# A change to a kernel

A Trainium2 kernel in Tile. Each change is traced through the code before it is run; then its result is given, and at the end why.

## The inputs

From the reference program:

~~~python
D_MODEL = 1024
BATCH = 1
SEQ = 1024
DEPTH = 1
ATTN_HEADS = 8
HEAD_DIM = 64
ATTN_WIDTH = ATTN_HEADS * HEAD_DIM
CONV_WIDTH = D_MODEL - ATTN_WIDTH
CONV_KERNEL = 31
D_FF = 2816
FFN_KERNEL = 3
BLOCK_Q = 128
IN_WIDTH = 3 * ATTN_WIDTH + 2 * CONV_WIDTH
EPS = 1e-6
kernel_name = "hybrid_stickbreak_conformer_convffn"
_drawn_inputs = setup_inputs
def setup_inputs(seed: int = 0) -> dict:
    key = jax.random.key(seed)
    ks = jax.random.split(key, 16)
    f32 = jnp.float32
    out_scale = (2.0 * DEPTH) ** -0.5
    def nrm(k, shape, s):
        return jax.random.normal(k, shape, f32) * s
    return {
        "x": jax.random.normal(ks[0], (BATCH, SEQ, D_MODEL), f32),
        "norm1_g": 1.0 + nrm(ks[1], (DEPTH, D_MODEL), 0.02),
        "w_in": nrm(ks[2], (DEPTH, D_MODEL, IN_WIDTH), D_MODEL ** -0.5),
        "q_norm_g": 1.0 + nrm(ks[3], (DEPTH, HEAD_DIM), 0.02),
        "k_norm_g": 1.0 + nrm(ks[4], (DEPTH, HEAD_DIM), 0.02),
        "conv_dw_w": nrm(ks[5], (DEPTH, CONV_KERNEL, CONV_WIDTH), CONV_KERNEL ** -0.5),
        "conv_dw_b": nrm(ks[6], (DEPTH, CONV_WIDTH), 0.01),
        "conv_ln_g": 1.0 + nrm(ks[7], (DEPTH, CONV_WIDTH), 0.02),
        "conv_ln_b": nrm(ks[8], (DEPTH, CONV_WIDTH), 0.01),
        "w_out": nrm(ks[9], (DEPTH, D_MODEL, D_MODEL), D_MODEL ** -0.5 * out_scale),
        "norm2_g": 1.0 + nrm(ks[10], (DEPTH, D_MODEL), 0.02),
        "w_up": nrm(ks[11], (DEPTH, D_MODEL, 2 * D_FF), D_MODEL ** -0.5),
        "ffn_dw_w": nrm(ks[12], (DEPTH, FFN_KERNEL, D_FF), FFN_KERNEL ** -0.5),
        "ffn_dw_b": nrm(ks[13], (DEPTH, D_FF), 0.01),
        "w_down": nrm(ks[14], (DEPTH, D_FF, D_MODEL), D_FF ** -0.5 * out_scale),
    }
def setup_inputs(seed=0):
    import zlib
    import numpy as np
    out = dict(_drawn_inputs(seed))
    spreads = {}
    factors = {'norm1_g': 5.309,
     'q_norm_g': 8.0,
     'k_norm_g': 8.0,
     'conv_dw_b': 8.0,
     'conv_ln_g': 22.666,
     'conv_ln_b': 46.503,
     'norm2_g': 5.506,
     'ffn_dw_b': 32.201}
    for name, (base, spread) in spreads.items():
        noise = np.random.default_rng([zlib.crc32(name.encode()), seed]).standard_normal(out[name].shape)
        drawn = base * np.exp(spread * noise) if base else spread * noise
        out[name] = __import__('jax').numpy.asarray(drawn.astype(out[name].dtype))
    for name, factor in factors.items():
        out[name] = (out[name] * factor).astype(out[name].dtype)
    return out
~~~

## The kernel

This version passes the check below. Parts that the changes do not touch are left out, as marked.

~~~python
from contextlib import ExitStack
import concourse.bass as bass
import concourse.tile as tile
from concourse import mybir
from concourse._compat import with_exitstack
from concourse.masks import make_identity
F32 = mybir.dt.float32
F32R = mybir.dt.float32r
BF16 = mybir.dt.bfloat16
AF = mybir.ActivationFunctionType
ALU = mybir.AluOpType
AX = mybir.AxisListType
PSUM = bass.MemoryType.PSUM
P = 128
S = 1024
D = 1024
NT = S // P
ND = D // P
H = 8
DH = 64
CW = 512
KC = 31
# ... lines 23 to 49 left out
        self.in_turn, self.given, self.taken = in_turn, {}, {}
        self.free = {name: [(0.0, i) for i in range(n)] for name, n in slots.items()}
        self.ops, self.tokens = [], []
    def token(self, name, free=False):
        t = Plan.Token(name)
        if name in self.in_turn and not free:
            t.turn = self.given.get(name, 0)
            self.given[name] = t.turn + 1
        self.tokens.append(t)
        return t
    def held(self, name, index):
        t = Plan.Token(name)
        t.index = index
# ... lines 63 to 65 left out
    def add(self, cost, *args):
        if not isinstance(cost, dict):
            cost, args = {cost: args[0]}, (lambda eng, f=args[1]: f(),) + args[2:]
        op = Plan.Op()
        op.cost, op.emit, op.key = cost, args[0], args[1]
        op.after = list(args[2]) if len(args) > 2 else []
        op.takes = list(args[3]) if len(args) > 3 else []
        op.end, op.engine, op.n, op.kb = None, None, len(self.ops), 512
        self.ops.append(op)
        return op
# ... lines 76 to 90 left out
        at = {e: busy.get(e, 0.0) for e in ("PE", "ACT", "DVE", "POOL", "SP")}
# ... lines 92 to 105 left out
        low = 0
# ... lines 107 to 176 left out
):
# ... lines 178 to 186 left out
    def f32(ap):
        return ap.bitcast(F32)
    cst = ctx.enter_context(tc.tile_pool(name="cst", bufs=1))
    ps_ctx = ExitStack()
    ps_ = ps_ctx.enter_context(tc.tile_pool(name="ps", bufs=1, space=PSUM, reuse_waits="tile"))
    def bank(token, shape, name, dt=F32):
        return ps_.tile(shape, dt, tag=f"{token.name}{token.index}", name=name)
    dram = ctx.enter_context(tc.tile_pool(name="dram", bufs=1, space=bass.MemoryType.DRAM))
    x_part = [dram.tile([P, D], F32, tag=f"xp{t}", name=f"x_part{t}") for t in range(NT)]
    conv_d = [dram.tile([P, 2, ND // 2, S // 2], F32, tag=f"conv{n}", name=f"conv_d{n}") for n in range(2)]
    x2_d = [dram.tile([P, D], F32, tag=f"x2{t}", name=f"x2_d{t}") for t in range(NT)]
    act_d = [dram.tile([P, S], F32, tag=f"act{f}", name=f"act_d{f}") for f in range(NF)]
    def const(shape, dt, name):
        return cst.tile(shape, dt, tag=name, name=name)
    const([P, 8], F32, "pad")
# ... lines 202 to 209 stand in the diff
    ident_r = const([P, P], F32R, "ident_r")
    nc.vector.tensor_copy(ident_r, made)
    ident = f32(ident_r)
    zero_b = const([P, P], BF16, "zero_b")
    nc.vector.memset(zero_b, 0.0)
# ... lines 215 to 220 left out
    at, n_rows = {}, 0
    for name, size in sizes:
        at[name] = n_rows
# ... lines 224 to 232 left out
        nc.gpsimd.tensor_scalar(dst, sums, scale, EPS, op0=ALU.mult, op1=ALU.add)
# ... lines 234 to 237 left out
    def mm3(ps, a_hi, a_lo, b_hi, b_lo, first, last):
        nc.tensor.matmul(ps, a_hi, b_hi, start=first, stop=False)
        nc.tensor.matmul(ps, a_hi, b_lo, start=False, stop=False)
        nc.tensor.matmul(ps, a_lo, b_hi, start=False, stop=last)
    HS = S // 2
    junk = const([P, DH], F32, "junk")
    qkv_ctx = ExitStack()
    qkvp = qkv_ctx.enter_context(tc.tile_pool(name="qkvp", bufs=1, reuse_waits="tile"))
# ... lines 246 to 254 left out
    hp0 = in_ctx.enter_context(tc.tile_pool(name="hp0", bufs=1, side="right", reuse_waits="tile"))
    hp = hp_ctx.enter_context(tc.tile_pool(name="hp", bufs=1, side="right", reuse_waits="tile"))
    cp = conv_ctx.enter_context(tc.tile_pool(name="cp", bufs=1, side="right", reuse_waits="tile"))
    n_whl, n_raw_of = [0], [0]
    def whl(shape, dt, name, index=None):
# ... lines 260 to 263 left out
    def raw(shape, dt, name, index=None):
# ... lines 265 to 268 left out
    def wide(token, shape, name, dt=F32):
# ... lines 270 to 274 left out
    for i in range(8):
        wp.tile([P, D], F32, tag=f"whl{i}", name=f"whl_first{i}")
    for i in range(4):
        convp.tile([P, S], F32, tag=f"co{i}", name=f"co_first{i}")
    for i in range(4):
        cp.tile([P, KC - 1 + S], F32, tag=f"pad{i}", name=f"pad_first{i}")
    def squares(token, name):
        return cp.tile([P, 512], F32, tag=f"squares{token.index}", name=name)
    h_hi, h_lo = [], []
# ... lines 284 to 296 stand in the diff
    def part_of(big_tile, i, words):
        return big_tile[:, i * words:(i + 1) * words]
    def in_order(start_at):
        last = {}
        for ins in nc.cur_bb.bb.instructions[start_at:]:
            if ins.engine in ORDERED:
                if ins.engine in last:
                    tc.add_manual_dep(ins, last[ins.engine].name, mybir.DependencyInfo(
# ... lines 305 to 308 left out
    for i in range(16):
        nc.tensor.matmul(idle, ident_b, zero_b.unsqueeze(1).to_broadcast([P, 4, P]), start=True, stop=True)
    done, big, nbs, ones_of, qkv = {}, {}, [None] * 4, [], {}
# ... lines 312 to 314 left out
        return op
    def norm_in(t, x, at_):
        xt = xs[t // 2][:, t % 2, :]
# ... lines 318 to 324 stand in the diff
        r.users += [c]
        h_ready[t] = []
        for i in range(2):
            s = plan.token("s")
            def turn(i=i, s=s):
                d["pt", i] = bank(s, [P, 4, P], f"hT{t}_{i}")
                for k in range(4):
                    nc.tensor.transpose(d["pt", i][:, k, :], xt[:, (4 * i + k) * P:(4 * i + k + 1) * P], ident)
# ... lines 333 to 335 left out
            e = add("DVE", 690, lambda i=i, where=where: nc.vector.tensor_tensor(
                h_lo[t // 4][where], d["pt", i], f32(h_hi[t // 4][where]), op=ALU.subtract), T(at_ + 1), [b])
# ... lines 338 to 341 left out
    def weights(name, srcs, shape, at_, key=None):
        d, room = {}, plan.token("wt")
        room.only = (2, 3) if name.startswith("glu") and key is not None else (0, 1)
# ... lines 345 to 349 left out
        def high():
            d["hi"], d["lo"] = [whl([P] + shape, F32R, f"{part}_{name}", r.index) for part, r in zip(("hi", "lo"), d["rooms"])]
            nc.scalar.copy(d["hi"], d["raw"])
        x = add("SP", 3500, load, T(at_ - LEAD_LOAD) if key is None else key, [], [room])
        a = add("ACT", 1060, high, T(at_ - LEAD_W), [x], d["rooms"])
        b = add({"DVE": 1300, "POOL": 2450}, lambda eng: (nc.vector if eng == "DVE" else nc.gpsimd).tensor_tensor(
            d["lo"], d["raw"], f32(d["hi"]), op=ALU.subtract), T(at_ - LEAD_W + 0.5), [a])
# ... lines 357 to 359 left out
    def project_weights(part, blk, at_, keys_=(None, None)):
# ... lines 361 to 367 left out
            d["sq"], d["rs"] = [small.tile([P, 8], F32, tag=f"{tag}8_{r.index}", name=f"{tag}_{name}") for tag in ("sq", "rs")]
# ... lines 369 to 381 left out
    def project(part, blk, ws, pairs, ats):
        done.setdefault((part, blk), [])
        for pair, at_ in zip(pairs, ats):
# ... lines 385 to 389 left out
                    def products(i=i, kk=kk, tok=tok, d=d, o=o, n=n, pair=pair):
                        if (part, blk) not in qkv:
                            qkv[part, blk] = qkvp.tile([P, NT, 256], F32, tag=f"{part}{blk}", name=f"{part}{blk}")
                        if i == kk == 0:
                            d["ps"] = bank(o, [P, 2, 256], f"{part}{blk}_{pair}")
                        w = ws[kk]
                        for k in range(4 * kk, 4 * kk + 4):
                            mm3(d["ps"][:, i, :], h_hi[n][:, k, tok], h_lo[n][:, k, tok], w["hi"][:, k % 4, :], w["lo"][:, k % 4, :],
                                k == 0, k == ND - 1)
# ... lines 399 to 403 left out
            def dst(d=d, pair=pair):
                return qkv[part, blk][:, 2 * pair:2 * pair + 2, :]
            if part == "v":
                a = add({"ACT": 590, "DVE": 690}, lambda eng, d=d, dst=dst: (nc.scalar.copy if eng == "ACT" else nc.vector.tensor_copy)(
                    dst(), d["ps"]), T(at_ + 6), [m])
                o.users += [a]
                done[part, blk] += [a]
                continue
            done[part, blk].append(normalized(f"{part}{blk}_{pair}", d, o, m, lambda dst=dst: dst().rearrange("p t c -> p (t c)"), at_ + 6))
    HALF = (KC - 1) // 2
    NE = HALF + HS
    conv_done, co, co_tokens = [], {}, [plan.token("wt", free=True) for c in range(3)]
# ... lines 416 to 425 stand in the diff
    def glu(c, ws, ats, conv_at, conv_to):
        nbt, d = plan.token("nb"), {}
        bodies = []
        def clear():
            d["pad"] = cp.tile([P, KC - 1 + S], F32, tag=f"pad{nbt.index}", name=f"cpad{c}").rearrange("p (e t) -> p e t", e=2)
            nc.gpsimd.memset(d["pad"][:, :, :HALF], 0.0)
        first = add("POOL", 150, clear, T(ats[0]), [], [nbt])
        for n, at_ in zip(range(2), ats):
            gate = None
            for j, part in enumerate("ba"):
                o, m = plan.token("o"), None
                e = {}
                for k in range(ND):
                    def products(k=k, part=part, o=o, e=e, n=n):
                        if k == 0:
                            e["ps"] = bank(o, [P, 512], f"glu_{part}{c}_{n}")
                        hi, lo = ws[part]["hi"], ws[part]["lo"]
                        mm3(e["ps"], hi[:, k, :], lo[:, k, :], h_hi[n][:, k, :], h_lo[n][:, k, :], k == 0, k == ND - 1)
# ... lines 444 to 456 left out
                    f = add("DVE", 690, lambda e=e, body=body, apart=apart: nc.vector.tensor_tensor(body(), apart(), body(), op=ALU.mult), T(at_ + 11), [m, gate])
                    bodies.append(f)
                o.users += [f]
        xsum, cacc, za, zb = [plan.token(name) for name in ("xsum", "cacc", "z", "z")]
        def both_sums(eng):
            d["xs"], d["c"] = scratch(xsum, NE), scratch(cacc, HS)
            (nc.gpsimd if eng == "POOL" else nc.vector).tensor_tensor(d["xs"], d["pad"][:, 0, :], d["pad"][:, 1, :], op=ALU.add)
        def key(i, of):
            return T(conv_at + (conv_to - conv_at) * i / of)
        last = add({"POOL": 1360, "DVE": 700}, both_sums, key(0, 1), bodies + norm_done + params_ready, [xsum, cacc])
# ... lines 467 to 497 left out
            last = add("POOL", 1310, lambda e=e: nc.gpsimd.tensor_tensor(d["c"], d["c"], e["t"], op=ALU.add), key(m, 16), [x, last])
# ... lines 499 to 507 left out
        e1 = add("DVE", 760, lambda: nc.vector.tensor_tensor(d["c"], d["c"], d["a"], op=ALU.subtract), key(1, 1), [last, a, b])
        e2 = add("DVE", 760, lambda: nc.vector.tensor_tensor(out_view()[:, 0, :], d["a"], out_view()[:, 0, :], op=ALU.add), key(1, 1), [first, b, e1])
        e3 = add("DVE", 760, lambda: nc.vector.tensor_tensor(out_view()[:, 1, :], d["c"], d["b"], op=ALU.subtract), key(1, 1), [e1, e2])
# ... lines 511 to 517 left out
    conv_normed, conv_stored = [], [[], []]
    def conv_norm(n, at_):
        half = slice(n * HS, (n + 1) * HS)
        d, normed = {}, []
        for t in range(4):
            s, r = plan.token("s"), plan.token("ln")
            def turn(t=t, s=s):
                d["pt", t] = bank(s, [P, 512], f"ln{n}_{t}")
                for c in range(4):
                    nc.tensor.transpose(d["pt", t][:, c * P:(c + 1) * P], co[c][:, n * HS + t * P:n * HS + (t + 1) * P], ident)
            def stats(t=t, r=r):
                st, d["mv", t], d["rs", t] = [small.tile([P, m], F32, tag=f"{tag}{r.index}", name=f"{tag}{n}_{t}") for tag, m in (("st", 6), ("mv", 2), ("lr", 1))]
# ... lines 530 to 536 stand in the diff
            b = add("DVE", 800, stats, k, [a], [r])
            c = add("POOL", 1450, lambda t=t: rstd(d["rs", t], d["mv", t][:, 1:2], 1.0), k, [b])
            f = add("DVE", 690, normal, k, [c] + conv_normed)
# ... lines 540 to 542 left out
        turned = []
        for c in range(4):
            s, r = plan.token("s"), plan.token("squares")
# ... lines 546 to 552 stand in the diff
            def dst(c=c):
                return co[c][:, half]
            def parts(c=c):
                return [d[part, c // 2][:, c % 2, :] for part in ("hi", "lo")]
            if c % 2 == 0:
                two = [plan.token("nb", free=True) for _ in range(2)]
                stores = []
            def high(c=c, parts=parts, dst=dst, two=two):
                if c % 2 == 0:
                    for part, token in zip(("hi", "lo"), two):
                        d[part, c // 2] = cp.tile([P, KC - 1 + S], F32R, tag=f"pad{token.index}", name=f"conv_{part}{n}_{c}")[:, :S].rearrange(
                            "p (c t) -> p c t", c=2)
                        nbs[token.index] = None
                nc.scalar.copy(parts()[0], dst())
# ... lines 567 to 570 left out
            m = add("POOL", 1310, lambda c=c, dst=dst: nc.gpsimd.tensor_tensor(dst(), dst(), d["gate", c], op=ALU.mult), k, [f])
# ... lines 572 to 575 left out
            e = add({"DVE": 690, "POOL": 1310}, lambda eng, parts=parts, dst=dst: (nc.vector if eng == "DVE" else nc.gpsimd).tensor_tensor(
                parts()[1], dst(), f32(parts()[0]), op=ALU.subtract), k, [h])
# ... lines 578 to 608 left out
        for which, cols, n in (("a", cols_a, n_rows), ("b", cols_b, KC * NC)):
# ... lines 610 to 612 left out
                nc.tensor.transpose(d["pt"][:, :n], rows[which][:n, :], ident[:n, :n])
            a = add("PE", 120, turn, T(30), [x], [s])
            b = add("DVE", 250, lambda cols=cols, n=n, d=d: nc.vector.tensor_copy(cols[:, :n], d["pt"][:, :n]), T(30), [a])
# ... lines 616 to 644 left out
    for part, blk, at_, pairs in (("k", 0, 124, (0, 1, 2, 3)), ("q", 0, 147, (0, 1, 2, 3)), ("v", 1, 170, (2, 3, 0, 1))):
# ... lines 646 to 649 left out
        tok = slice((t % 4) * P, (t % 4 + 1) * P)
        for k in range(ND):
            def products(k=k):
                if k == 0:
                    d["ps"] = bank(o, [P, 512], f"qk{t}")
                if "both" not in qkv:
                    qkv["both"] = both = qkvp.tile([P, NT, 512], F32, tag="qk1", name="qk1")
                    qkv["q", 1], qkv["k", 1] = both[:, :, :256], both[:, :, 256:]
                hi, lo = [w_qk[k // 2][part].rearrange("p k b c -> p k (b c)") for part in ("hi", "lo")]
                mm3(d["ps"], h_hi[t // 4][:, k, tok], h_lo[t // 4][:, k, tok], hi[:, k % 2, :], lo[:, k % 2, :], k == 0, k == ND - 1)
# ... lines 660 to 671 left out
        words = bank(one_token, [P, S // 2], "one")
# ... lines 673 to 681 left out
    def queries_keys(t):
        tok = slice((t % 4) * P, (t % 4 + 1) * P)
# ... lines 684 to 689 left out
            def products(k=k):
                if k == 0:
                    d["ps"] = bank(o, [P, 512], f"qk{t}")
                hi, lo = [w_qk[k // 2][part].rearrange("p k b c -> p k (b c)") for part in ("hi", "lo")]
                mm3(d["ps"], h_hi[0][:, k, tok], h_lo[0][:, k, tok], hi[:, k % 2, :], lo[:, k % 2, :], k == 0, k == ND - 1)
# ... lines 695 to 698 left out
        room = plan.token("squares")
        def square():
            d["sq"], d["rs"] = [small.tile([P, 8], F32, tag=f"{tag}8_{room.index}_", name=f"{tag}_qk{t}") for tag in ("sq", "rs")]
# ... lines 702 to 709 left out
        b = add("DVE", 620, lambda: nc.vector.tensor_reduce(d["sq"], d["squares"].rearrange("p (h d) -> p h d", d=DH), axis=AX.X, op=ALU.add),
                key(0.5), [a])
        c = add("POOL", 1900, lambda: rstd(d["rs"], d["sq"], 1.0 / DH), key(0.5), [b])
        e = add("DVE", 750, scale, key(0.5), [c])
        room.users += [b]
# ... lines 715 to 718 left out
    early, late = {}, {}
    base = 0.0
    def late_room():
# ... lines 722 to 727 stand in the diff
        return big[name]
    def unit(h):
        blk = h // 4
        ready = list(qk_done.values()) if blk else done["k", 0]
        kst, khl = plan.token("kst"), plan.token("khl") if h else plan.token("nb", free=True)
        stage = {}
        def staged():
            if h:
                stage["k"] = part_of(kept("keys"), 0, S)
# ... lines 737 to 740 left out
        def split_op(part, dst, e, key, after, token):
            d = {}
            def high(eng):
                d["t"] = dst().rearrange("p (t a d) -> p t a d", a=2, d=DH)
                d["src"] = qkv[part, blk][:, :, (h % 4) * DH:(h % 4 + 1) * DH]
                if eng == "ACT":
                    nc.scalar.copy(d["t"][:, :, e, :], d["src"])
                else:
                    nc.gpsimd.tensor_scalar(d["t"][:, :, e, :], d["src"], 1.0, 0.0, op0=ALU.mult, op1=ALU.add)
            def low():
                nc.gpsimd.tensor_tensor(d["t"][:, :, 1 - e, :], d["src"], f32(d["t"][:, :, e, :]), op=ALU.subtract)
# ... lines 752 to 755 left out
        for i in range(2):
# ... lines 757 to 761 left out
                    nc.tensor.transpose(d["pt"][:, j * P:(j + 1) * P], keys[:, (4 * i + j) * P:(4 * i + j + 1) * P], ident_r)
            def out_of(eng, i=i, d=d):
                copy = nc.scalar.copy if eng == "ACT" else nc.vector.tensor_copy
# ... lines 765 to 770 left out
        vst = plan.token("vst")
        v2 = split_op("v", lambda: part_of(kept("rest"), vst.index, S), h % 2, base - 1.5, k2 + done["v", blk] + second_used, vst)
        if not blk:
            early["v"], early["all"] = v2, v2 + k2
        return kst, k_ready, vst, v2
    for h, half in [(h, half) for h in range(H) for half in range(2)]:
        blk, c0, e = h // 4, (h % 4) * DH, h % 2
        mine = slice(c0, c0 + DH)
        if half == 0:
            kst, k_ready, vst, v2 = unit(h)
# ... lines 781 to 787 stand in the diff
        def turn(d=d, h=h, half=half, s=s):
            d["pt"] = bank(s, [P, 512], f"qT{h}_{half}")
            for i in range(4):
                nc.tensor.transpose(d["pt"][:, i * P:(i + 1) * P], d["twice"][:, i, :, :].rearrange("p a d -> p (a d)"), ident)
        def q_high(d=d, room=room):
            d["ql"], d["qh"] = part_of(kept("rest"), 4 + room.index, 512), part_of(kept("keys"), 6 + room.index, 512)
# ... lines 794 to 799 stand in the diff
        q_ready = add("DVE", 740, q_low, base - 2.4, [b])
        qd.users += [x, a]
        s.users += [b, q_ready]
        if not blk:
            early["all"] = early["all"] + [x]
        q = d
        i = base
        for g in (2 * half, 2 * half + 1):
            ws = []
            for u in range(2):
# ... lines 810 to 844 left out
                def scan(d=d, o=o, w=w):
                    nb = d["nb"]
                    rev = nb[:, S - 1:o - 1:-1] if o else nb[:, S - 1::-1]
                    nc.vector.tensor_tensor_scan(rev, rev, ones_of[0][:, :w], 0.0, op0=ALU.mult, op1=ALU.add)
                def times(d=d, o=o, w=w):
                    nc.gpsimd.tensor_tensor(d["wt"][:, :w], d["wt"][:, :w], d["nb"][:, o + 1:S + 1], op=ALU.mult)
                a = add("DVE", 130 + 2.1 * w, scan, i - AHEAD_SCAN + 0.3 * u, ones)
                b = add("POOL", 310 + 1.5 * w, times, i - AHEAD_SCAN + 0.3 * u, [a] + twos)
                nbt.users += [b]
                ws.append((b, d, wtt))
            last = None
# ... lines 856 to 896 stand in the diff
                vst.users += [last]
                for _, _, wtt in ws:
# ... lines 899 to 910 stand in the diff
            i += 0.4 * (g + 1)
        base = i
    C0, C1 = CONV_FROM, CONV_TO
    w_conv, halves, ys, wd = {}, {}, {}, {}
    w_ready, m_made = [], []
    def w_out_rows(k):
        room = plan.token("whl")
        def load():
            if not wd:
                for part, pool in (("hh0", hp0), ("hl0", hp)):
                    wd[part] = pool.tile([P, 4 * S], F32R, tag=part, name=f"w_{part}")
# ... lines 922 to 926 left out
        b = add("DVE", 1300, lambda: nc.vector.tensor_tensor(w_conv[k][1], wd[k], f32(w_conv[k][0]), op=ALU.subtract), C0 + W_SHIFT + 0.1 * k, [a])
        room.users += [x, a, b]
        w_ready.append(b)
    def conv_half(n, k0, k1):
        def key(x):
            return k0 + (k1 - k0) * x
        for t in range(4 * n, 4 * n + 4):
# ... lines 934 to 948 left out
            for nn in range(2):
                o, r, m = plan.token("o"), plan.token("squares"), None
                cols = slice(nn * 512, (nn + 1) * 512)
                for kk in range(4):
                    def products(nn=nn, kk=kk, t=t, d=d, cols=cols, o=o):
                        if kk == 0:
                            d["ps", nn] = bank(o, [P, 512], f"op{t}_{nn}")
                        mm3(d["ps", nn], d["m"][:, 0, kk, :], d["m"][:, 1, kk, :], w_conv[kk][0][:, cols], w_conv[kk][1][:, cols], kk == 0, kk == 3)
# ... lines 957 to 963 left out
                c = add("ACT", 600, out_of, k(nn / 2 + 0.5), [m], [r])
                f = add("POOL", 1290, summed, k(nn / 2 + 0.5), [c, xl])
# ... lines 966 to 969 left out
            xr.users += [st]
    for k in range(4):
        w_out_rows(k)
    for n in range(2):
        conv_half(n, C0 + n * (C1 - C0) / 2, C0 + (n + 1) * (C1 - C0) / 2)
    B, w_attn = {}, {}
    def pair_tile(room, name):
        return qkvp.tile([P, 2, D], F32R, tag=("k0", "q0")[room.index], name=name)
    def w_attn_rows(k):
        room, rooms = plan.token("pair"), [plan.token("whl") for _ in range(2)]
        d = {}
        def load():
            d["raw"] = f32(pair_tile(room, f"rawo{k}"))[:, 0, :]
            nc.sync.dma_start(d["raw"], w_out[k * P:(k + 1) * P, :])
        def high():
            w_attn[k] = [whl([P, D], F32R, f"{part}o{k}", r.index) for part, r in zip(("hi", "lo"), rooms)]
            nc.scalar.copy(w_attn[k][0], d["raw"])
        key = WA_FROM + 0.2 * k
        x = add("SP", 4000, load, key - 0.5, early["all"], [room])
        a = add("ACT", 1060, high, key, [x], rooms)
        b = add("DVE", 1300, lambda: nc.vector.tensor_tensor(w_attn[k][1], d["raw"], f32(w_attn[k][0]), op=ALU.subtract), key, [a])
        room.users += [x, a, b]
    def new_block(names, pool, tag):
        t = pool.tile([P, 2 * len(names), 4, HS], F32R, tag=tag, name=f"b{names[0]}")
# ... lines 994 to 1002 left out
    psz, pso = [ps_ctx.enter_context(tc.tile_pool(name=f"ps_{n}", bufs=b, space=PSUM, reuse_waits="tile"))
# ... lines 1004 to 1013 left out
    plan = Plan({"z": 4, "o": 2, "xt": 3, "h2": 2, "v": 2, "m": 2, "t": 1, "small": 4}, in_turn=("xt", "h2", "v", "m", "t"))
    add = plan.add
# ... lines 1016 to 1018 left out
        g2.append(op.tile([P, D], F32, tag="h2", name="g2_row", bufs=2))
        nc.sync.dma_start(g2[0], norm2_g[0].rearrange("(o d) -> o d", o=1).to_broadcast([P, D]))
    def gain_copy(i):
        g2.append(psz.tile([P, 512], F32, tag="z", name=f"g2_{i}"))
# ... lines 1023 to 1029 left out
    def tokens(t, key):
        hr, r = [plan.token(name) for name in ("h2", "small")]
        xr, mr = plan.token("xt"), plan.token("m")
        d = {}
        tok = slice(t * P, (t + 1) * P)
        where = (slice(None), slice(None), slice(t % 4 * P, (t % 4 + 1) * P))
        def load():
            d["x"] = op.tile([P, D], F32, tag="xt", name=f"x2_{t}", bufs=3)
            nc.sync.dma_start(d["x"], x_part[t])
# ... lines 1039 to 1058 stand in the diff
            o.users += [f]
            adds.append(f)
        st = add("SP", 3000, lambda: nc.sync.dma_start(x2_d[t], d["x"]), key, adds)
        xr.users += [st]
        def square():
            d["sq"], d["rs"] = [small.tile([P, 1], F32, tag=f"{tag}{r.index}", name=f"{tag}2_{t}") for tag in ("sq", "rs")]
            d["h"] = op.tile([P, D], F32, tag="h2", name=f"h2_{t}", bufs=2)
            nc.scalar.activation(d["h"], d["x"], AF.Square, accum_out=d["sq"])
# ... lines 1067 to 1069 left out
        for nn in range(2):
            cols = slice(nn * 512, (nn + 1) * 512)
            z = plan.token("z")
            f = add("DVE", 690, lambda nn=nn, cols=cols: nc.vector.scalar_tensor_tensor(
                d["h"][:, cols], d["x"][:, cols], d["rs"], g2[1 + nn], op0=ALU.mult, op1=ALU.mult), key + 0.5, [f] + g2_ready)
            r.users += [f]
            xr.users += [f]
            def turn(nn=nn):
                d["b", nn] = psz.tile([P, 4, P], F32, tag="z", name=f"h2T{t}_{nn}")
# ... lines 1079 to 1088 left out
        def both(name, src, after, lows, raw=None):
            a = add("ACT", 600, lambda: nc.scalar.copy(B[name][0][where], src()), key, after)
            e = add(lows, lambda eng: (nc.vector if eng == "DVE" else nc.gpsimd).tensor_tensor(
                B[name][1][where], (raw or src)(), f32(B[name][0][where]), op=sub), key, [a] + (copies if raw else []))
# ... lines 1093 to 1106 left out
        vr, copies, before = raws["ready", t - 4]
# ... lines 1108 to 1113 left out
        d1 = add("DVE", 690, lambda: nc.vector.tensor_tensor(d["t1"], d["b", 0], d["t1"], op=sub), key, [c3] + before)
        d2 = add("DVE", 690, lambda: nc.vector.tensor_tensor(d["t2"], d["b", 1], d["t1"], op=sub), key, [d1, m2])
# ... lines 1116 to 1176 left out
            def high():
                t = (op.tile([P, 2, 4, P], F32R, tag="m", name=f"a{name}_0", bufs=1) if name == "22" else
                     whl([P, 2, 4, P], F32R, f"a{name}_0"))
                A[name] = (t[:, 0], t[:, 1])
                nc.scalar.copy(A[name][0], src(of))
# ... lines 1182 to 1204 left out
    def up(f, A):
        def product(a, b):
            ps = (pso.tile([P, 512], F32, tag="bank", name=f"u{f}_{a}") if a in ("11", "12") else
                  psz.tile([P, 512], F32, tag="z", name=f"u{f}_{a}"))
            (ah, al), (bh, bl) = A[a], B[b]
            for k in range(4):
# ... lines 1211 to 1217 stand in the diff
        tt(g0, product("12", "21"), v0, op=ALU.add)
        tt(g1, product("S2", "T2"), v0, op=ALU.add)
        tt(v0, product("S3", "T3"), g1, op=ALU.add)
        p5 = product("S1", "T1")
        tt(g1, p5, g1, op=ALU.add)
        tt(v1, p5, v0, op=ALU.add)
        tt(g1, product("S4", "22"), g1, op=ALU.add)
        tt(v0, product("22", "T4"), v0, op=ALU.add)
        nc.scalar.activation(y, g, AF.Identity, scale=par("fw", (KF - 1) * NF + f), bias=par("fb", f))
        for j in range(1, KF):
            nc.vector.scalar_tensor_tensor(y[:, j:], g[:, :S - j], par("fw", (KF - 1 - j) * NF + f), y[:, j:],
                                           op0=ALU.mult, op1=ALU.add)
# ... lines 1230 to 1236 stand in the diff
        up(f, A)
        if f + 1 < NF:
            A = sums_up(f + 1, raw_next)
    raw_slots = [None] * 2 + [(op, "xt", 3)] * 3 + [(op, "v", 2)] * 2 + [(op, "m", 1)]
# ... lines 1241 to 1305 left out
    sums = hp0.tile([P, 4, D], F32, tag="hh0", name="c_1")
    sums = {c: [sums[:, 2 * i + k // 2, k % 2 * HS:(k % 2 + 1) * HS] for k in range(4)] for i, c in enumerate(("11", "21"))}
# ... lines 1308 to 1310 left out
    hp_ctx.close()
    up_ctx = ExitStack()
    dn = up_ctx.enter_context(tc.tile_pool(name="dn", bufs=1, side="right", reuse_waits="tile"))
# ... lines 1314 to 1320 stand in the diff
    for name in ("11", "21", "12", "22"):
        for s in range(4):
            nc.sync.dma_start(sums[name][s], block(x2_d, name, s))
    banks = {}
    for i in range(len(PAIRS)):
        for n, name in enumerate(using):
# ... lines 1327 to 1332 left out
            for s in range(4):
                tok = slice(s * P, (s + 1) * P)
                if begins:
                    banks[which, s] = psz.tile([P, HS], F32, tag="z", name=f"dn{i}_{name}_{s}")
                ps = banks[which, s]
                for j, ((ah, al), (bh, bl)) in enumerate(parts):
                    first, last = begins and j == 0, j == len(parts) - 1
# ... lines 1340 to 1375 left out
~~~

## The check

Each version is built for the chip and then run in the instruction-level simulator with its race detector on. The run must end, and the outputs must be finite and agree with the reference within bounds. A version can fail by a data race, a semaphore race, a deadlock, NaN or inf, wrong values, a read of memory that it has not written, or a refusal by the build. The simulator fills memory that was never written with NaN and refuses most reads of bytes that still belong to an earlier tile. Tile gives a tile its slot at its first write; tiles of one tag take their slots in the order in which the code first writes them, while other ready work may be reordered; a deadlock over slots is found when the kernel is built.

## Change 1, to the kernel above

~~~diff
--- before.py
+++ after.py
@@ -202,8 +202,11 @@
     small = ctx.enter_context(tc.tile_pool(name="small", bufs=1))
     mix_ctx = ExitStack()
     mixp = mix_ctx.enter_context(tc.tile_pool(name="mixp", bufs=1, reuse_waits="tile"))
-    attn_out = mixp.tile([P, ND // 2, S], F32, tag="attn_out", name="attn_out")
-    made = attn_out[:, 1, :P]
+    attn = [mixp.tile([P, 3, S], F32, tag="attn", name="attn"), mixp.tile([P, S], F32, tag="attn_2", name="attn_first")]
+    ROWS = (0, 1, 3, 2)
+    def attn_row(c):
+        return attn[1] if c == 2 else attn[0][:, ROWS.index(c), :]
+    made = attn_row(1)[:, :P]
     make_identity(nc, made)
     ident_b = const([P, P], BF16, "ident_b")
     nc.vector.tensor_copy(ident_b, made)
@@ -284,13 +287,13 @@
     for n in range(2):
         h_hi.append((hp if n else hp0).tile([P, ND, HS], F32R, tag=f"hh{n}", name=f"h_hi{n}"))
         h_lo.append(hp.tile([P, ND, HS], F32R, tag=f"hl{n}", name=f"h_lo{n}"))
-    g1, sums_b = attn_out[:, 0, :], attn_out[:, 3, S - P:]
+    g1, sums_b = attn_row(0), attn_row(3)[:, S - P:]
     nc.scalar.dma_start(g1, norm1_g.to_broadcast([P, D]))
     warm = const([P, 1], F32, "warm")
     nc.scalar.activation(warm, expo[:, :1], AF.Sigmoid)
-    plan = Plan({"s": 3, "z": 2, "o": 3, "nb": 4, "wt": 5, "tl": 2, "th": 2, "khl": 1, "kst": 2, "vst": 2, "q": 2,
+    plan = Plan({"s": 3, "z": 2, "o": 3, "nb": 4, "wt": 5, "tl": 2, "th": 2, "tld": 1, "thd": 1, "khl": 1, "kst": 2, "vst": 2, "q": 2,
                  "qd": 2, "squares": 1, "whl": 8, "pair": 2, "norm": 4, "xsum": 2, "cacc": 2, "term": 3, "ln": 4, "rs8": 4},
-                in_turn=("nb", "wt", "th", "tl", "kst", "vst", "q", "qd"))
+                in_turn=("nb", "wt", "th", "tl", "thd", "tld", "kst", "vst", "q", "qd"))
     add = plan.add
     def T(us):
         return (us - FIRST_STAGE) / 8.0
@@ -318,7 +321,7 @@
         d, r = {}, plan.token("norm")
         def square():
             d["sq"], d["rs"] = [small.tile([P, 1], F32, tag=f"{tag}{r.index}", name=f"{tag}{t}") for tag in ("sq", "rs")]
-            nc.scalar.activation(attn_out[:, 1 + t % 2, :], xt, AF.Square, accum_out=d["sq"])
+            nc.scalar.activation(attn_row(1 + t % 2), xt, AF.Square, accum_out=d["sq"])
         a = add("ACT", 1300, square, T(at_), [x], [r])
         b = add("POOL", 1450, lambda: rstd(d["rs"], d["sq"], 1.0 / D), T(at_), [a])
         c = add("DVE", 1290, lambda: nc.vector.scalar_tensor_tensor(xt, xt, d["rs"], g1, op0=ALU.mult, op1=ALU.mult), T(at_), [b])
@@ -416,10 +419,12 @@
     for c in range(3):
         co_tokens[c].only = (2 + c,)
     co3_tokens = [plan.held("tl", i) for i in range(2)]
-    z_scratch = {"xsum": 0, "cacc": 2 * NE, "term": 2 * NE + 2 * HS}
+    z_scratch = {"xsum": 0, "cacc": 2 * NE}
     def scratch(token, words):
-        at_ = z_scratch[token.name] + token.index * words
-        return attn_out.rearrange("p c t -> p (c t)")[:, at_:at_ + words]
+        if token.name == "term" and token.index:
+            return part_of(attn[1], token.index - 1, words)
+        at_ = z_scratch[token.name] + token.index * words if token.name != "term" else 2 * NE + 2 * HS
+        return attn[0].rearrange("p c t -> p (c t)")[:, at_:at_ + words]
     def glu_weights(c, at_, key=None):
         return {part: weights(f"glu_{part}{c}", [w_in_k[:, :, base + c * P:base + (c + 1) * P]], [ND, P], at_ + i, key)
                 for i, (part, base) in enumerate((("b", 3 * 512 + CW), ("a", 3 * 512)))}
@@ -530,7 +535,7 @@
                 nc.vector.bn_stats(st, d["pt", t])
                 nc.vector.bn_aggr(d["mv", t], st)
             def normal(t=t):
-                nc.vector.tensor_scalar(attn_out[:, t // 2, t % 2 * 512:(t % 2 + 1) * 512], d["pt", t], d["mv", t][:, 0:1], d["rs", t],
+                nc.vector.tensor_scalar(attn[0][:, t // 2, t % 2 * 512:(t % 2 + 1) * 512], d["pt", t], d["mv", t][:, 0:1], d["rs", t],
                                         op0=ALU.subtract, op1=ALU.mult)
             k = T(at_ + t)
             a = add("PE", 440, turn, k, conv_done, [s])
@@ -546,7 +551,7 @@
             def turn(c=c, s=s):
                 d["pt", c] = bank(s, [P, 512], f"lnT{n}_{c}")
                 for t in range(4):
-                    nc.tensor.transpose(d["pt", c][:, t * P:(t + 1) * P], attn_out[:, t // 2, t % 2 * 512 + c * P:t % 2 * 512 + (c + 1) * P], ident)
+                    nc.tensor.transpose(d["pt", c][:, t * P:(t + 1) * P], attn[0][:, t // 2, t % 2 * 512 + c * P:t % 2 * 512 + (c + 1) * P], ident)
             def gate(c=c, r=r):
                 d["gate", c] = squares(r, f"gate{n}_{c}")
                 nc.scalar.activation(d["gate", c], d["pt", c], AF.Sigmoid, scale=par("lg", c), bias=par("lb", c))
@@ -722,6 +727,17 @@
         if not late:
             late["t"] = qkvp.tile([P, NT, 256], F32, tag="v0", name="late").rearrange("p t c -> p (t c)")
         return late["t"]
+    cleared, on_diagonal = {}, [[], []]
+    def diagonal(blk, name):
+        return part_of(cleared["room", blk], name == "tld", 512)
+    def clear(blk, after, key):
+        def zeros():
+            cleared["room", blk] = (qkvp.tile([P, 2 * D], F32R, tag="k0", name="diagonal_1") if blk else
+                                    mixp.tile([P, S], F32R, tag="attn_2", name="diagonal_0"))
+            for name in ("thd", "tld"):
+                nc.scalar.copy(diagonal(blk, name)[:, :P], zero_b)
+        cleared[blk] = add("ACT", 500, zeros, key, after)
+    clear(0, conv_done, -4.0)
     def kept(name):
         if name not in big:
             big[name] = hp.tile([P, 4 * S], F32R, tag={"keys": "hh1", "rest": "hl1"}[name], name=name)
@@ -781,7 +797,7 @@
         qd, room, s, d = plan.token("qd"), plan.token("q"), plan.token("s"), {}
         def double(d=d, qd=qd, mine=mine, blk=blk, half=half):
             src = qkv["q", blk][:, 4 * half:4 * half + 4, mine]
-            spare = late_room()[:, :S] if blk else attn_out[:, 3, :]
+            spare = late_room()[:, :S] if blk else attn_row(3)
             d["twice"] = part_of(spare, qd.index, 512).rearrange("p (t a d) -> p t a d", a=2, d=DH)
             for a in range(2):
                 nc.sync.dma_start(d["twice"][:, :, a, :], src)
@@ -794,6 +810,8 @@
             nc.scalar.activation(d["qh"], d["pt"], AF.Identity, scale=qgain)
         def q_low(d=d):
             nc.vector.scalar_tensor_tensor(d["ql"], d["pt"], qgain, f32(d["qh"]), op0=ALU.mult, op1=ALU.subtract)
+        if blk not in cleared:
+            clear(blk, early["all"], base - 4.0)
         x = add("SP", 4000, double, base - 4.0, (list(qk_done.values()) if not half else []) + early["v"] if blk else done["q", 0] + conv_done, [qd])
         a = add("PE", 440, turn, base - 2.4, [x] + second_used, [s])
         b = add("ACT", 710, q_high, base - 2.4, [a] + second_used, [room])
@@ -856,41 +874,52 @@
             if g % 2 == 0:
                 po, pd = plan.token("o"), {}
             for sp in range(g + 1):
-                s, th, tl, d = plan.token("s"), plan.token("th"), plan.token("tl"), {}
-                def turned(d=d, g=g, sp=sp, ws=ws, h=h, pd=pd, po=po, s=s):
+                diag = sp == g
+                s, th, tl, d = plan.token("s"), plan.token("thd" if diag else "th"), plan.token("tld" if diag else "tl"), {}
+                def turned(d=d, g=g, sp=sp, ws=ws, h=h, pd=pd, po=po, s=s, diag=diag):
                     if g % 2 == 0 and sp == 0:
                         pd["po"] = bank(po, [P, 2, 256], f"po{h}_{g}")
                     d["pt"] = pt = bank(s, [P, 2, 256], f"wT{h}_{g}_{sp}")
                     for j in range(2):
                         sb = 2 * sp + j
                         for u in range(2):
-                            dst = pt[:, j, u * P:(u + 1) * P]
-                            if sb > 2 * g + u:
-                                nc.tensor.matmul(dst, zero_b, ident_b, start=True, stop=True)
-                            else:
-                                nc.tensor.transpose(dst, ws[u][1]["wt"][:, sb * P:(sb + 1) * P], ident)
-                def high(eng, d=d, th=th):
-                    d["th"] = part_of(big["rest"], 6 + th.index, 512).rearrange("p (j t) -> p j t", j=2)
-                    (nc.scalar.copy if eng == "ACT" else nc.vector.tensor_copy)(d["th"], d["pt"])
-                def low(d=d, h=h, g=g, sp=sp, tl=tl):
+                            if sb <= 2 * g + u:
+                                nc.tensor.transpose(pt[:, 1 - j if diag else j, u * P:(u + 1) * P], ws[u][1]["wt"][:, sb * P:(sb + 1) * P], ident)
+                def made(part):
+                    return part.rearrange("p j t -> p (j t)")[:, P:]
+                def high(eng, d=d, th=th, diag=diag, blk=blk, made=made):
+                    d["th"] = (diagonal(blk, "thd") if diag else part_of(big["rest"], 6 + th.index, 512)).rearrange("p (j t) -> p j t", j=2)
+                    copy = nc.scalar.copy if eng == "ACT" else nc.vector.tensor_copy
+                    if diag:
+                        copy(made(d["th"]), made(d["pt"]))
+                    else:
+                        copy(d["th"], d["pt"])
+                def low(d=d, tl=tl, diag=diag, blk=blk, made=made):
+                    if diag:
+                        d["tl"] = diagonal(blk, "tld").rearrange("p (j t) -> p j t", j=2)
+                        nc.vector.tensor_tensor(made(d["tl"]), made(d["pt"]), f32(made(d["th"])), op=ALU.subtract)
+                        return
                     if "tl" not in big:
                         big["tl"] = convp.tile([P, 2, 2, 256], F32R, tag="co3", name="tl")
                     d["tl"] = big["tl"][:, tl.index]
                     nc.vector.tensor_tensor(d["tl"], d["pt"], f32(d["th"]), op=ALU.subtract)
-                def products(d=d, g=g, sp=sp, pd=pd, vst=vst):
+                def products(d=d, g=g, sp=sp, pd=pd, vst=vst, diag=diag):
                     for j in range(2):
                         sb = 2 * sp + j
                         vs = part_of(big["rest"], vst.index, S)[:, sb * P:(sb + 1) * P]
-                        nc.tensor.matmul(pd["po"][:, g % 2, :], vs, d["th"][:, j, :], start=sb == 0, stop=False)
-                        nc.tensor.matmul(pd["po"][:, g % 2, :], vs, d["tl"][:, j, :], start=False, stop=sb == 2 * g + 1)
+                        for part in ("th", "tl"):
+                            nc.tensor.matmul(pd["po"][:, g % 2, :], vs, d[part][:, 1 - j if diag else j, :], start=sb == 0 and part == "th",
+                                             stop=sb == 2 * g + 1 and part == "tl")
                 k = i + 0.15 * sp
                 takes_po = g % 2 == 0 and sp == 0
-                a = add("PE", 435, turned, k, [ws[0][0], ws[1][0]] + ([] if takes_po else [po_taken]), [s] + ([po] if takes_po else []))
+                a = add("PE", 330 if diag else 435, turned, k, [ws[0][0], ws[1][0]] + ([] if takes_po else [po_taken]), [s] + ([po] if takes_po else []))
                 if takes_po:
                     po_taken = a
-                b = add({"ACT": 600, "DVE": 690}, high, k, [a], [th])
-                c = add("DVE", 680, low, k, [b], [tl])
+                b = add({"ACT": 490, "DVE": 555} if diag else {"ACT": 600, "DVE": 690}, high, k, [a, cleared[blk]], [th])
+                c = add("DVE", 550 if diag else 680, low, k, [b], [tl])
+                on_diagonal[blk] += [b, c]
                 last = add("PE", 480, products, k, [c] + v2 + ([last] if last else []))
+                on_diagonal[blk].append(last)
                 s.users += [b, c]
                 th.users += [last, c]
                 tl.users += [last]
@@ -899,12 +928,16 @@
                     wtt.users += [a]
             if g % 2:
                 pa, pb = slice(e * DH, (e + 1) * DH), slice((1 - e) * DH, (2 - e) * DH)
-                dst = attn_out[pa, h // 2, half * 512:(half + 1) * 512]
-                def copied(dst=dst, pd=pd, pb=pb):
-                    nc.scalar.copy(dst, pd["po"].rearrange("p a t -> p (a t)")[pb, :])
+                def dst(h=h, half=half, pa=pa):
+                    return attn_row(h // 2)[pa, half * 512:(half + 1) * 512]
+                def copied(dst=dst, pd=pd, pb=pb, h=h):
+                    if h == 4 and len(attn) < 3:
+                        attn.append(True)
+                        attn[1] = mixp.tile([P, S], F32, tag="attn_2", name="attn_last")
+                    nc.scalar.copy(dst(), pd["po"].rearrange("p a t -> p (a t)")[pb, :])
                 def summed(dst=dst, pd=pd, pa=pa):
-                    nc.vector.tensor_tensor(dst, pd["po"].rearrange("p a t -> p (a t)")[pa, :], dst, op=ALU.add)
-                a = add("ACT", 580, copied, i + 0.3, [last, prev_last] + conv_normed)
+                    nc.vector.tensor_tensor(dst(), pd["po"].rearrange("p a t -> p (a t)")[pa, :], dst(), op=ALU.add)
+                a = add("ACT", 580, copied, i + 0.3, [last, prev_last] + conv_normed + (on_diagonal[0] if blk else []))
                 b = add("DVE", 690, summed, i + 0.3, [a])
                 po.users += [a, b]
             prev_last = last
@@ -1039,20 +1072,23 @@
         def m_high():
             d["m"] = (op.tile([P, 2, 4, P], F32R, tag="m", name=f"m{t}", bufs=1) if mr.index else
                       raw([P, 2, 4, P], F32R, f"m{t}", 0))
-            nc.scalar.copy(d["m"][:, 0], attn_out[:, :, tok])
+            nc.scalar.copy(d["m"][:, 0, 3], attn[1][:, tok])
         xl = add("SP", 4000, load, key - 2, [], [xr])
         adds = []
-        a = add("ACT", 600, m_high, key, [], [mr])
-        b = add({"DVE": 700, "POOL": 1330}, lambda eng: (nc.vector if eng == "DVE" else nc.gpsimd).tensor_tensor(
-            d["m"][:, 1], attn_out[:, :, tok], f32(d["m"][:, 0]), op=ALU.subtract), key, [a])
+        a = add("ACT", 250, m_high, key, [], [mr])
+        b = [add({"DVE": 260, "POOL": 460}, lambda eng: (nc.vector if eng == "DVE" else nc.gpsimd).tensor_tensor(
+            d["m"][:, 1, 3], attn[1][:, tok], f32(d["m"][:, 0, 3]), op=ALU.subtract), key, [a])]
+        a = add("ACT", 480, lambda: nc.scalar.copy(d["m"][:, 0, :3], attn[0][:, :, tok]), key, [a])
+        b += [add({"DVE": 560, "POOL": 1000}, lambda eng: (nc.vector if eng == "DVE" else nc.gpsimd).tensor_tensor(
+            d["m"][:, 1, :3], attn[0][:, :, tok], f32(d["m"][:, 0, :3]), op=ALU.subtract), key, [a])]
         for nn in range(2):
             o = plan.token("o")
             cols = slice(nn * 512, (nn + 1) * 512)
             def products(nn=nn, cols=cols):
                 d["ps", nn] = pso.tile([P, 512], F32, tag="bank", name=f"opa{t}_{nn}")
                 for kk in range(4):
-                    mm3(d["ps", nn], d["m"][:, 0, kk, :], d["m"][:, 1, kk, :], w_attn[kk][0][:, cols], w_attn[kk][1][:, cols], kk == 0, kk == 3)
-            m = add("PE", 2730, products, key, [b], [o])
+                    mm3(d["ps", nn], d["m"][:, 0, kk, :], d["m"][:, 1, kk, :], w_attn[ROWS[kk]][0][:, cols], w_attn[ROWS[kk]][1][:, cols], kk == 0, kk == 3)
+            m = add("PE", 2730, products, key, b, [o])
             ops_done.append(m)
             f = add("DVE", 690, lambda nn=nn, cols=cols: nc.vector.tensor_tensor(d["x"][:, cols], d["ps", nn], d["x"][:, cols], op=ALU.add), key, [m, xl])
             mr.users += [m]
@@ -1211,7 +1247,7 @@
                 mm3(ps, ah[:, k, :], al[:, k, :], bh[:, k, :], bl[:, k, :], k == 0, k == 3)
             return ps
         tt = nc.vector.tensor_tensor
-        g, v = gv[:, f % 2, :], gv[:, 2 + f % 2, :]
+        g, v = gv[f % 2], gv[2 + f % 2]
         y = op.tile([P, S], F32, tag="h2", name=f"y{f}", bufs=2)
         g0, g1, v0, v1 = g[:, :HS], g[:, HS:], v[:, :HS], v[:, HS:]
         nc.scalar.copy(v0, product("11", "11"))
@@ -1230,7 +1266,8 @@
         nc.scalar.activation(y, y, AF.Silu)
         tt(y, v, y, op=ALU.mult)
         nc.sync.dma_start(act_d[f], y)
-    gv = mixp.tile([P, 4, S], F32, tag="attn_out", name="gv")
+    gv = mixp.tile([P, 3, S], F32, tag="attn", name="gv")
+    gv = [gv[:, k, :] for k in range(3)] + [mixp.tile([P, S], F32, tag="attn_2", name="gv_3")]
     for f in range(NF):
         if f + 1 < NF:
             raw_next = load_up(f + 1)
@@ -1314,7 +1351,7 @@
     def quarters(tiles):
         return [t[:, k * HS:(k + 1) * HS] for t in tiles for k in range(2)]
     sums["12"] = quarters([op.tile([P, D], F32, tag="h2", name=f"c12_{k}", bufs=2) for k in range(2)])
-    sums["22"] = quarters([gv[:, k, :] for k in (0, 2)])
+    sums["22"] = quarters([gv[0], gv[2]])
     def block(src, name, s):
         t = s + 4 * (name[0] == "2")
         return src[t][:, HS:] if name[1] == "2" else src[t][:, :HS]
~~~

### Trace

1. Hunks in order.
 - `attn_out` [P,4,S] (tag "attn_out") becomes `attn[0]` [P,3,S] (tag "attn") plus `attn[1]` [P,S] (tag "attn_2"), with `ROWS = (0, 1, 3, 2)`.
 - `g1`, `sums_b`, and the square scratch go through `attn_row`. The plan gains one-slot tokens "thd" and "tld", both in turn.
 - `scratch` moves term 1 and 2 into `attn[1]`. `normal` and the lnT transposes use `attn[0]`.
 - New `clear`/`diagonal`: block 0 uses tag "attn_2", block 1 uses qkvp tag "k0".
 - The diagonal step skips the zero matmul and swaps the halves. `copied` opens `attn_last` in "attn_2".
 - `tokens` fills `m` in two pieces and reorders `w_attn`. `gv` becomes a list of four rows.

2. Do the scratch words fit the three-row tile? NE = 15+512 = 527. xsum takes words 0..1053, cacc 1054..2077, and term 0 takes 2078..2589, inside 3072. Terms 1 and 2 take words 0..511 and 512..1023 of `attn[1]` when `words` is HS, as for `d["c"]`; the lines calling it for terms are left out. `sums_b` is now words 2944..3071, clear of term 0. `normal` uses rows 0 and 1, words 0..2047. The block-0 `double` uses row 3, words 2048..3071, which term 0 also touched, and it follows `conv_done`.

3. Diagonal step, g=0, sp=0. For j=0, sb=0: u=0 and u=1 go to half `1 - j` = 1, words 256..511. For j=1, sb=1: u=0 is skipped (1 > 0), and u=1 goes to half 0, words 128..255. So `made`, words 128..511, is fully written in PSUM, and words 0..127 are never read there. In SBUF, words 0..127 come from `nc.scalar.copy(diagonal(blk, name)[:, :P], zero_b)` and `b` waits for `cleared[blk]`. At g=3, sp=3 the blocks are sb=6 and 7 with the same layout; sp=0..2 are full and keep `j`. The products read `1 - j if diag else j`, matching the layout.

4. PSUM groups: `start` is set only at sb==0 and part "th", and `stop` at sb==2g+1 and "tl", as before the rewrite. The zero region question for g and g+1 sharing a bank is unchanged: g+1 starts after g's products through `last` or `po_taken` order, and a start clears bits, not data. No new fault there.

5. Does the tag "attn_2" chain close? The order is attn_first, diagonal_0, attn_last, gv_3. diagonal_0 is opened by `clear(0, conv_done, -4.0)`, after the conv users. `copied` for block 1 waits for `on_diagonal[0]`, which by then holds every b, c and products of heads 0..3. `if h == 4 and len(attn) < 3` rebinds `attn[1]` before the write, and `dst()` is evaluated late. Heads 4 and 5 cover both partition halves of row 2. This tag is ordered properly.

6. `m` slots: slot 3 holds row 2 (from `attn[1]`), slots 0..2 hold rows 0, 1, 3. `w_attn[ROWS[kk]]` gives 0, 1, 3, 2. That matches, and `m` waits for both subtractions in the list `b`. `gv[0]`, `gv[2]` are [P,S], so `quarters` slices legally. Byte totals stay: 12 + 4 KiB against 16 KiB.

7. Now tag "k0". `diagonal_1` is [P, 2*D] F32R, 8192 bytes, equal to the qkv k0 tile. Its lifetime runs from `clear(1, early["all"], base - 4.0)`, key about 12 if `base` starts block 1 at 16 (each head adds 0.4*(1+2+3+4) = 4), to the last products of head 7, near key 32. Who else opens "k0"? `pair_tile` does: `tag=("k0", "q0")[room.index]`, for `rawo{k}`, k = 0..3, with two "pair" rooms. With four tiles over two rooms, some `rawo` likely sits in "k0".

8. What orders those against diagonal_1? The load is `x = add("SP", 4000, load, key - 0.5, early["all"], [room])`. Its waits are `early["all"]`, finished with block 0, and the "pair" room, whose users are only x, a and b of the same function. Block 1's diagonal takes no "pair" token. `on_diagonal[1]` is filled but no printed line reads it, while `on_diagonal[0]` is the guard used for "attn_2". So the planner regards room 0 as free for the whole of block 1.

9. Case one: the load of a `rawo` is emitted after the clear but before the last diagonal operations. `rawo` gets its slot at its first write, which must await every accessor of diagonal_1, including those traced later. `high` of `w_attn_rows` on ACT and its subtraction on DVE then wait for that load. `in_order` adds manual dependencies along engines in `ORDERED`; its members are left out. If ACT or DVE is among them, diagonal copies queued behind `high` cannot run, and the slot is never released: a cycle. A `low` of a later diagonal is always on DVE, so one later head is enough.

10. Case two: a `rawo` takes "k0" before the clear. Then the clear on ACT needs that tile's `high` and subtraction done. With `high` keyed at WA_FROM, later than 12, the clear stands ahead of it on ACT and the same kind of cycle arises.

11. Is there an escape? Only if the plan emits all "k0" `rawo` loads after head 7's last diagonal products. The sole steering is the key WA_FROM, whose value is left out, as are the planner's rules. The load depends only on block 0, which suggests prefetch during block 1 on an otherwise light SP queue, so that the weights are ready for `tokens`. The two-room rotation makes at least one "k0" load likely inside that span.

12. Remaining places: the nested `def made` rebinds the outer name only after `make_identity` and the identity copies used it, and it is bound as a default. "tl" with its `held` co3 tokens is first needed at g=1, and `big["tl"]` is still opened on demand. Both close.

13. Weighing: arithmetic, layout and "attn_2" hold. The riskiest new access is diagonal_1 in "k0", shared with `rawo` and guarded by nothing printed. A missing wait here would not race, since Tile holds the slot; it would close a wait cycle found when the kernel is built. The forecast is a deadlock, with a pass possible if WA_FROM puts the loads after the last diagonal.

Verdict before the run: it deadlocks (chance of passing: 42 in 100).

### Result

The version deadlocked.

~~~text
DeadlockException: Deadlock detected!
Tile rawo3_4868 (needed by I-4869, InstDMACopy from kernel.py::1016) is waiting for a slot of tag 'q0' of pool 'qkvp' (bufs=1); all of that tag's slots are held by rawo1_4699.
Tile rawo0_4697 (needed by I-4698, InstDMACopy from kernel.py::1016) is waiting for a slot of tag 'k0' of pool 'qkvp' (bufs=1); all of that tag's slots are held by diagonal_1_3449.
Tile z7_6_0_4752 (needed by I-4753, InstMatmult from kernel.py::842) is waiting for a slot of tag 'z0' of pool 'ps' (bufs=1); all of that tag's slots are held by z7_5_0_4710.
If the tiles on a line above must be live at the same time, raise bufs= for their tag or give some of them another tag.
  line 1408, in kernel: with _tile.TileContext(nc, schedule_with_timeline_sim=True) as tc:
~~~

## Trying a fix

Steps 7 to 9 found this fault: the message has rawo0_4697 waiting for tag 'k0', held by diagonal_1_3449. Its load must also wait for `on_diagonal[1]`, complete before `w_attn_rows` is called. The 'q0' wait of rawo3_4868 behind rawo1_4699 and the 'z0' wait likely follow from it.

~~~diff
--- before.py
+++ after.py
@@ -1019,5 +1019,5 @@
             nc.scalar.copy(w_attn[k][0], d["raw"])
         key = WA_FROM + 0.2 * k
-        x = add("SP", 4000, load, key - 0.5, early["all"], [room])
+        x = add("SP", 4000, load, key - 0.5, early["all"] + on_diagonal[1], [room])
         a = add("ACT", 1060, high, key, [x], rooms)
         b = add("DVE", 1300, lambda: nc.vector.tensor_tensor(w_attn[k][1], d["raw"], f32(w_attn[k][0]), op=ALU.subtract), key, [a])
~~~

The loads are now planned after every diagonal copy, subtraction and product of heads 4 to 7, so no engine can meet a weight copy ahead of an operation that frees `diagonal_1`. Both 'pair' rooms wait, though only 'k0' needs it, which avoids relying on how the planner picks rooms. The risk is that the later loads shift the tail of the plan against left-out operations, or that another slot fault was hidden. A pass is more likely than not. Chance of passing: 80 in 100.

The patched version passed the check.

The run confirms that the added wait removes the deadlock; the patched version was not run on a chip. It cures the fault with more order than needed: loads into "q0" wait too. A "pair" token kept to room 0, taken by the clear of block 1 and with the operations of `on_diagonal[1]` as its users, could supply the order as well. That the plan puts the loads behind the added operations rests on the planner's lines, which are left out. The other two waits are gone with the same one change, which fits their following from the first.

## Why change 1 failed

Tile frees a slot after all its tile's accessors, later ones included, so a later tenant's first write in the one-slot tag "k0" waits for the earlier tenant's last use. If that use is itself ordered behind something that waits for this first write, the waits close a cycle. Planning the first write after the last use rules that out. Before the change, `early["all"]` gave that order against block 0's key tile, and the "pair" token gave it among the `rawo` tiles. Neither covers block 1's diagonal operations.

On a chip. The build stops while the instructions are being ordered, so no program exists and nothing reaches a chip.

The trace in hindsight. The forecast was right, by the real cause. Steps 7 and 8 decided it. The result settles step 9's case one; step 10's opposite order did not occur.

Step 4 is false where it says that g+1 starts after g's products "through `last` or `po_taken` order". `last = None` is set anew for each g, and `po_taken` is only the first transposes of the even g, so no printed dependency orders the products of g+1 after those of g. The change leaves this as it was, and the deadlock does not come from it.

Steps 9 to 11 rested on left-out lines: `ORDERED`, WA_FROM and the planner's rules; step 11's prefetch was a guess that the message bears out. The "Only" of step 11 is too strict: a load planned earlier closes a cycle only if some use of `diagonal_1` is ordered behind that load or behind an operation that waits for it. The message also lists "q0" and "z0" waits, which no step foresaw. The edges that close the cycle, likely engine-order dependencies, are not named in it; the patched version passes with the `rawo` loads' dependencies as the one thing altered.

To carry over. When a change puts a new long-lived tile under a one-slot tag, list the other tiles opened under that tag, before and after it. For each pair, check that no remaining use of the earlier tile is ordered behind something that waits for the later tile's first write. A token or a dependency that orders the first write after the last use is enough.
